# Gated attention with a depthwise-convolution branch over prompt and sample tokens

A Trainium2 kernel in Tile, and a series of changes to it. Each change is traced through the code, then its result is given.

The kernel handles 1024 prompt and 32 sample tokens, splits float32 operands into high and low F32R parts, and projects them with three matmuls per tile accumulated in PSUM. One branch runs a 31-tap depthwise convolution whose taps are drawn from the list `taps` between other work. The attention loop takes 16 heads in four stages each: `most` finds row maxima for the next head, `least` puts them into rows 64 to 67 of `QA`, `weights` exponentiates scores into `PT` and adds them up in `acc`, and `values` multiplies by `V` into `ot`. After each pair of heads `sums` divides `ot` by the summed weights, multiplies by the gate and stores it to `s_o`, while `fill` interleaves gate projections. Dependencies on the tiles order the engines, each tag's `bufs` bounds its live tiles, and `issue_after` adds a few queue-order edges.

## The inputs

The reference program's inputs, by name, type and shape:

~~~text
x_prompt: float32 [1, 1024, 1024]
x_sample: float32 [1, 32, 1024]
cache_k: float32 [1, 1, 512, 16, 64]
cache_v: float32 [1, 1, 512, 16, 64]
cache_logf: float32 [1, 1, 512, 16]
state_conv: float32 [1, 1, 30, 1024]
norm_g: float32 [1, 1024]
w_in: float32 [1, 1024, 9232]
b_f: float32 [1, 16]
q_g: float32 [1, 64]
k_g: float32 [1, 64]
w_dw: float32 [1, 31, 1024]
b_dw: float32 [1, 1024]
ln_g: float32 [1, 1024]
ln_b: float32 [1, 1024]
w_pa: float32 [1, 1024, 1024]
w_pb: float32 [1, 1024, 1024]
w_out: float32 [1, 1024, 1024]
~~~

## The kernel

This version passes the check below. Parts that the changes do not touch are left out, as marked.

~~~python
from contextlib import ExitStack
import numpy as np
import concourse.bass as bass
import concourse.tile as tile
from concourse import mybir
F32 = mybir.dt.float32
F32R = mybir.dt.float32r
BF16 = mybir.dt.bfloat16
AF = mybir.ActivationFunctionType
ALU = mybir.AluOpType
AX = mybir.AxisListType
D = 1024
T = 1024
TS = 32
TT = T + TS
PAST = 512
H = 16
HD = 64
KT = 8
CH = 352
KC = 31
EPS = 1e-6
UW = 30 + T + 30 + TS
CW = T + 30 + TS
LNO = ((0,), (1, 2), (3,), (4, 5), (6,), (7,), ())
LNEXP = "natural_log_exp_and_others"
NFILL = 22
R_U, R_V, R_QK, R_G, R_A = 0.25, 0.17, 0.19, 0.27, 0.12
NWARM = 46
SAT = (2, 6, 10, 14)
SKEYS = PAST + TS
VC = 260
GROUPS = ("ua", "ub", "ga", "ma", "k", "q", "gb", "mb")
OUTW = ("pb", "pa", "out")
WIDX = {(g, f): i * 8 + f for i, g in enumerate(GROUPS + OUTW) for f in range(8)}
V_NG, V_BDW, V_LNG, V_LNB, V_QG, V_KG, V_WDW, V_BF = 0, 8, 16, 24, 32, 33, 34, 282
NV = 298
C_ID, C_CM, C_SM, C_BO, C_KM = 0, 128, 256, 288, 416
NCST = 544
WSP = ((0, 3), (3, 6), (6, 8))
XCH = ((0, 256), (256, 384), (640, 416))
def build(tc, xT, xt, wv, wf, ckT, cv, clT, stT, vec, cst, yT, kT, vO, lfO, cpT, csT):
    nc = tc.nc
    es = ExitStack()
    PS = bass.MemoryType.PSUM
    def pool(name, bufs=1, stack=es, **kw):
        return stack.enter_context(tc.tile_pool(name=name, bufs=bufs, reuse_waits="tile", **kw))
    dram = es.enter_context(tc.tile_pool(name="scr", bufs=1, space=bass.MemoryType.DRAM))
    s_q = dram.tile([2, D, T], F32, name="s_q")
    s_k = dram.tile([2, D, T], F32, name="s_k")
    s_v = dram.tile([8, 128, D], F32, name="s_v")
    s_vs = dram.tile([TS, D], F32, name="s_vs")
    s_aq = dram.tile([H, 8, T], F32, name="s_aq")
    s_ak = dram.tile([H, 8, T], F32, name="s_ak")
    s_cs = dram.tile([H, SKEYS], F32, name="s_cs")
    s_g = {g: dram.tile([8, 128, TT], F32, name=f"s_{g}") for g in ("ma", "mb", "ga", "gb")}
    s_ya = dram.tile([8, 128, TT], F32, name="s_ya")
    s_y = dram.tile([8, 128, TT], F32, name="s_y")
    s_o = dram.tile([8, 128, TT], F32, name="s_o")
    s_m = dram.tile([128, TT], F32, name="s_m")
# ... lines 61 to 63 left out
    mean = lnp.tile([128, TT], F32, name="mean")
    rstd = lnp.tile([128, TT], F32, name="rstd")
    rawp = [wp]
    def f32(ap):
        return ap.bitcast(F32)
    def load_raw(key, offset=2000):
        with tc.high_priority(offset=offset):
            rawp.append(rawp.pop(0))
            raw = rawp[-1].tile([128, KT, 128], F32, name="raw", tag="raw", bufs=1)
            nc.sync.dma_start(raw, wf[WIDX[key]])
        return raw
    def split_w(raw, offset=2000):
        with tc.high_priority(offset=offset):
            wh = wp.tile([128, KT, 128], F32R, name="wh", tag="wh")
            nc.scalar.copy(wh, raw)
            wl = wp.tile([128, KT, 128], F32R, name="wl", tag="wl")
            for k0, k1 in WSP:
                nc.gpsimd.tensor_sub(wl[:, k0:k1, :], raw[:, k0:k1, :], f32(wh[:, k0:k1, :]))
        return wh, wl
    def mms(ps, w, rh, rl, sl, kts=range(KT), first=True, last=True):
        wh, wl = w
        n, N = 0, 3 * len(kts)
        for kt in kts:
            for a, b in ((wh, rh), (wl, rh), (wh, rl)):
                nc.tensor.matmul(ps, a[:, kt, :], b(kt, sl), start=(first and n == 0), stop=(last and n == N - 1))
                n += 1
    def csl(c):
        return slice(c * CH, (c + 1) * CH)
    late = []
    chores = []
    pace = {"tick": 0, "n": 0, "rate": 0.0, "credit": 0.0}
    def later(n, fn):
        pace["n"] += 1
        late.append((pace["tick"] + n, pace["n"], fn))
        late.sort(key=lambda e: e[:2])
# ... lines 99 to 113 left out
    def fetch():
        if plan:
            key = plan.pop(0)
            if not plan:
                rawp[:] = [wp]
            split[key] = split_v(key[1]) if key[0] == "v" else split_w(load_raw(key))
    def steps(key, rh, rl, pspool, evac):
        w = split.pop(key) if key in split else split_w(load_raw(key))
        for c in range(3):
            ps = pspool.tile([128, CH], F32, name="pj", tag="pj")
# ... lines 124 to 133 left out
    def proj(*a):
        for _ in steps(*a):
            pass
    xp = pool("xp")
    xh = xp.tile([128, KT, TT], F32R, name="xh", tag="h")
    xl = xp.tile([128, KT, TT], F32R, name="xl", tag="l")
    X = lambda kt, sl: xh[:, kt, sl]
    XL = lambda kt, sl: xl[:, kt, sl]
    sg = pool("sg")
    def t352(name, bufs):
        return sg.tile([128, CH], F32, name=name, tag=name, bufs=bufs)
# ... lines 145 to 147 left out
    class Banks:
        n = 0
        def tile(self, *a, **k):
            self.n += 1
            return (pq if self.n % 5 == 4 else pjA).tile(*a, **k)
# ... lines 153 to 161 left out
    def pump(n):
        for _ in range(min(n, len(taps))):
            taps.pop(0)()
    PCS = ((0, T, 0), (T + 30, TS, T))
    sides = {}
    def shift_of(y):
        shift = cvp.tile([128, TT], F32, name="shift", bufs=1)
        ones = cvp.tile([128, 128], F32R, name="ones", bufs=1)
        nc.gpsimd.memset(f32(ones), 1.0)
        yr = vp.tile([128, CW], F32R, name="yr", bufs=1)
        nc.scalar.copy(yr, y)
        later(5, lambda: shift_sums(ones, yr, shift))
    def shift_sums(ones, yr, shift):
        with tc.high_priority(offset=3000):
            for c in range(3):
                pm = st.tile([128, 512], F32, name="psh", tag="st")
                for a, b in pieces(c * CH, CH):
                    o = slice(b.start - 30, b.stop - 30)
                    nc.tensor.matmul(pm[:, a], ones, yr[:, o], start=True, stop=True)
                nc.scalar.mul(shift[:, csl(c)], pm[:, :CH], 1.0 / 128)
        nc.sync.dma_start(s_m, shift)
        sides["shift"] = shift
        taps[:0] = sums(0)
    def kept(f, y):
        nc.sync.dma_start(s_y[f, :, :T], y[:, :T])
        nc.sync.dma_start(s_y[f, :, T:], y[:, T + 30:])
    def from_shift(f, y):
        shift = sides["shift"]
        for o, n, a in PCS:
            nc.vector.tensor_sub(y[:, o:o + n], y[:, o:o + n], shift[:, a:a + n])
    def into_sums(f, y):
        for o, n, a in PCS:
            if f == 0:
                nc.vector.tensor_copy(mean[:, a:a + n], y[:, o:o + n])
            else:
                nc.vector.tensor_add(mean[:, a:a + n], mean[:, a:a + n], y[:, o:o + n])
        nc.scalar.activation(y, y, AF.Square)
        eng = nc.vector if f == 6 else nc.gpsimd
        for o, n, a in PCS:
            if f == 0:
                eng.tensor_copy(rstd[:, a:a + n], y[:, o:o + n])
            else:
                eng.tensor_add(rstd[:, a:a + n], rstd[:, a:a + n], y[:, o:o + n])
        if f == 7:
            sides["ready"] = True
    def sums(f):
        return [lambda: from_shift(f, sides["y", f]), lambda: into_sums(f, sides["y", f])]
    def conv_taps(f):
        u = us.pop(f)
        def tap(i):
            w = vec_t[:, V_WDW + f * KC + i:V_WDW + f * KC + i + 1]
            if i == 0:
                y = sides["y", f] = cvt[0].tile([128, CW], F32, name="y", tag="y")
                nc.scalar.activation(y, u[:, 0:CW], AF.Identity, bias=vcol(V_BDW, f), scale=w)
                return 0.1
            y = sides["y", f]
            t = nc.vector.scalar_tensor_tensor(y, u[:, i:i + CW], w, y, op0=ALU.mult, op1=ALU.add)
            if f == 7:
                tc.keep_in_program_order(t)
            if i == KC - 1:
                kept(f, y)
        items = [lambda i=i: tap(i) for i in range(KC)]
        if f == 7:
            taps.extend(pend + items)
            pend.clear()
        else:
            taps.extend(items[:4] + pend + items[4:])
            pend[:] = sums(f) if f else []
    def pieces(o, n):
        if o + n <= T:
            return ((slice(0, n), slice(30 + o, 30 + o + n)),)
        return ((slice(0, T - o), slice(30 + o, 30 + T)), (slice(T - o, n), slice(60 + T, 60 + T + TS)))
    def u_tile(f):
        if f > 2:
            pump(len(taps) - 66)
        u = us[f] = cvt[0].tile([128, UW], F32, name="u", tag="u", bufs=3 if f < 7 else 1)
        nc.gpsimd.memset(u[:, 0:30], 0.0)
        nc.sync.dma_start(u[:, 30 + T:60 + T], stT[f])
        return u
    def u_done(f):
        u = us[f]
        nc.sync.dma_start(cpT[f], u[:, T:T + 30])
        nc.sync.dma_start(csT[f], u[:, 62 + T:62 + T + 30])
        conv_taps(f)
    def u_steps(f, pj):
        u = u_tile(f)
        def ev_ub(c, sl, ps):
            for a, b in pieces(c * CH, CH):
                nc.scalar.copy(u[:, b], ps[:, a])
            if c == 2:
                for b in (slice(30, 30 + T), slice(60 + T, 60 + T + TS)):
                    sides["sigmoid"] = nc.scalar.activation(u[:, b], u[:, b], AF.Sigmoid)
        def ev_ua(c, sl, ps):
            for a, b in pieces(c * CH, CH):
                nc.vector.tensor_mul(u[:, b], ps[:, a], u[:, b])
        for g, ev in (("ub", ev_ub), ("ua", ev_ua)):
            for _ in steps((g, f), X, XL, pj, ev):
                yield
        u_done(f)
    def u_proj(*a, **k):
        for _ in u_steps(*a, **k):
            pass
    xi = ExitStack()
    xip = pool("xip", 1, stack=xi, side="right")
    vec_t = cp.tile([128, NV], F32, name="vec_t")
    cst_t = xip.tile([128, NCST], F32, name="cst_t")
    xtok = {}
    def load_tok(t):
        r = min(128, TT - 128 * t)
        xtok[t] = xip.tile([128, D], F32, name="xtok", tag="xtok", bufs=9)
        if r < 128:
            nc.gpsimd.memset(xtok[t], 0.0)
        nc.sync.dma_start(xtok[t][:r], xt[128 * t:128 * t + r, :])
    order = ExitStack()
    E = mybir.EngineType
    order.enter_context(tc.manual_schedule(engines={E.PE, E.DVE, E.Activation}))
    raws = [xip.tile([128, KT, 128], F32, name="raw0", tag="raw0", bufs=2) for _ in range(2)]
    with tc.high_priority(offset=9000):
# ... lines 280 to 288 left out
        idle = xip.tile([128, CH], F32R, name="idle")
        nc.vector.memset(f32(idle), 0.0)
        warm = tr.tile([128, 512], F32, name="warm", tag="tr")
        for i in range(NWARM):
            nc.tensor.matmul(warm[:, :256], idle[:, :128], idle[:, :256], start=(i == 0), stop=(i == NWARM - 1))
    def vcol(base, f):
        return vec_t[:, base + f:base + f + 1]
    eps_t = cp.tile([128, 1], F32, name="eps_t")
    nc.vector.memset(eps_t, EPS)
    ident = cp.tile([128, 128], F32, name="ident")
    smask = cp.tile([128, TS], F32, name="smask")
    cmask = cp.tile([128, 128], F32, name="cmask")
    kmask = cp.tile([128, 128], F32, name="kmask")
    bones = cp.tile([128, 128], F32R, name="bones", tag="ob")
    qg8 = cp.tile([128, 1], F32, name="qg8")
    qs_t = cp.tile([128, 8, TS], F32, name="qs_t")
    ks_t = cp.tile([128, 8, TS], F32, name="ks_t")
    os_t = cp.tile([128, 8, TS], F32, name="os_t")
    rs9 = cp.tile([128, 9], F32, name="rs9")
    cq = cp.tile([128, 4], F32, name="cq")
    nc.vector.memset(rs9, 1.0)
    nc.scalar.preload_act_table_set(LNEXP)
    def newton(out, v, y):
        nc.vector.tensor_mul(out, y, y)
        nc.vector.scalar_tensor_tensor(out, out, -0.5, v, op0=ALU.mult, op1=ALU.mult)
        nc.vector.scalar_tensor_tensor(out, out, 1.5, y, op0=ALU.add, op1=ALU.mult)
    half = slice(0, D // 2), slice(D // 2, D)
    rows = lambda t: min(128, TT - 128 * t)
    def squares(t, act=True, sl=slice(0, D), acc=None):
        r = rows(t)
        acc = rs9[:r, t:t + 1] if acc is None else acc
        sq = xip.tile([128, D], F32, name="sq", tag="sq", bufs=2)[:r, sl]
        x = xtok[t][:r, sl]
        if act:
            nc.scalar.activation(sq, x, AF.Square, accum_out=acc)
        else:
            nc.vector.scalar_tensor_tensor(sq, x, 1.0, x, op0=ALU.mult, op1=ALU.mult, accum_out=acc)
    def root(t0, nt):
        rs = rs9[:, t0:t0 + nt]
        v, y = [xip.tile([128, 4], F32, name=f"n4{i}", tag=f"n4{i}", bufs=2)[:, :nt] for i in range(2)]
        nc.vector.tensor_scalar(v, rs, 1.0 / D, EPS, op0=ALU.mult, op1=ALU.add)
        nc.scalar.activation(y, v, AF.Ln)
        nc.scalar.activation(y, y, AF.Exp, scale=-0.5)
        return lambda: newton(rs, v, y)
    def scale(t, h, pool=False):
        r = rows(t)
        x, f = xtok[t][:r, half[h]], rs9[:r, t:t + 1]
        if pool:
            nc.gpsimd.tensor_scalar(x, x, f, 1.0, op0=ALU.mult, op1=ALU.mult)
        else:
            nc.vector.tensor_scalar(x, x, f, None, op0=ALU.mult)
    behind = []
    def x_split(c, ws, u, jobs):
        o, n = XCH[c]
        sl = slice(o, o + n)
        pss = [pj.tile([128, 512], F32, name="pj", tag="pj") for _ in range(2)]
# ... lines 345 to 356 left out
        for kt in range(KT):
            pt = tr.tile([128, 512], F32, name="ptx", tag="tr") if kt % 3 == 2 else st.tile([128, 512], F32, name="ptx", tag="st")
# ... lines 359 to 371 left out
    ua0 = xip.tile([128, TT], F32, name="ua0")
    ws0 = [[xip.tile([128, KT, 128], F32R, name=a, tag=a, bufs=2) for a in ("wh0", "wl0")] for _ in range(2)]
    def high(i, p):
        ks = slice(*WSP[p])
        nc.scalar.copy(ws0[i][0][:, ks, :], raws[i][:, ks, :])
    def low(i, p, eng):
        ks = slice(*WSP[p])
        eng.tensor_sub(ws0[i][1][:, ks, :], raws[i][:, ks, :], f32(ws0[i][0][:, ks, :]))
    part = cp.tile([128, 1], F32, name="part")
# ... lines 381 to 394 left out
    def rooted(t0, nt):
        steps_of[t0] = root(t0, nt)
    def consts():
        nc.vector.tensor_copy(smask, cst_t[:, C_SM:C_SM + TS])
        nc.vector.tensor_copy(cmask, cst_t[:, C_CM:C_CM + 128])
        nc.vector.tensor_copy(kmask, cst_t[:, C_KM:C_KM + 128])
        nc.vector.tensor_copy(bones, cst_t[:, C_BO:C_BO + 128])
        nc.vector.tensor_scalar(qg8, vec_t[:, V_QG:V_QG + 1], 0.125, None, op0=ALU.mult)
# ... lines 403 to 408 left out
    V, G = nc.vector, nc.gpsimd
# ... lines 410 to 439 left out
    z = zp.tile([128, 9, H], F32, name="z")
# ... lines 441 to 443 left out
    xsm = vp.tile([128, KT, TS], F32, name="xsm", bufs=1)
    nc.vector.tensor_add(xsm, f32(xh[:, :, T:]), f32(xl[:, :, T:]))
    def split_v(c):
        wh2, wl2, raws2 = [], [], []
        for hf in range(2):
            with tc.high_priority(offset=1500):
                raw = vp.tile([128, 4, VC], F32, name="vraw", tag="vraw", bufs=2)
                nc.sync.dma_start(raw, wv[c, :, hf * 4:hf * 4 + 4, :])
                wh = vp.tile([128, 4, VC], F32R, name="vwh", tag="vwh", bufs=4)
                nc.scalar.copy(wh, raw)
                wl = vp.tile([128, 4, VC], F32R, name="vwl", tag="vwl", bufs=4)
# ... lines 455 to 459 left out
        def running():
            ps = pj.tile([128, 512], F32, name="pjs", tag="pj")
            for n in range(2):
                for j in range(4):
                    nc.tensor.matmul(ps[32 * j:32 * j + 32, :VC], xsm[:, 2 * j + n, :],
                                     raws2[j // 2][:, (2 * j + n) % 4, :], start=(n == 0), stop=(n == 1))
            pace["credit"] -= 1.3
            later(4, lambda: gathered(ps))
        def gathered(ps):
            v4 = vp.tile([TS, 4, VC], F32, name="v4", tag="v4", bufs=1)
            for j in range(4):
                nc.scalar.copy(v4[:, j, :], ps[32 * j:32 * j + 32, :VC])
            vs = vp.tile([TS, VC], F32, name="vs", tag="vs", bufs=1)
            nc.vector.tensor_reduce(vs, v4.rearrange("p j n -> p n j"), axis=AX.X, op=ALU.add)
            nc.vector.tensor_copy(z[:TS, 8, 4 * c:4 * c + 4], vs[:, 256:])
            nc.sync.dma_start(vO[T:, 256 * c:256 * c + 256], vs[:, :256])
            nc.sync.dma_start(s_vs[:, 256 * c:256 * c + 256], vs[:, :256])
# ... lines 477 to 480 left out
    for c in range(4):
# ... lines 482 to 486 left out
            def shifted():
                shift_of(sides["y", 0])
# ... lines 489 to 491 left out
        for t in range(8):
            ps = pj.tile([128, 512], F32, name="pjv", tag="pj")
# ... lines 494 to 503 left out
            vf = vp.tile([128, 256], F32, name="vf", tag="vf", bufs=6)
# ... lines 505 to 510 left out
    NZ = 9 * H
    zf = z.rearrange("p a b -> p (a b)")
    def small(name):
        return fp.tile([128, NZ], F32, name=name, tag=name)
    lf = fp.tile([128, 9, H], F32, name="lf")
    lfs = lf, lf.rearrange("p a b -> p (a b)")
    def log_sigmoid():
        lf, lff = lfs
        az, ee, s2, ac = small("az"), small("ee"), small("s2"), small("ac")
        V = nc.vector
# ... lines 521 to 539 left out
    def forget_sums():
        lfT = fp.tile([H, TT], F32, name="lfT")
        def turned(c):
            pt = tr.tile([128, 512], F32, name="ptr", tag="tr")
            for t in range(4 * c, min(4 * c + 4, 9)):
                r = 128 if t < 8 else TS
                nc.tensor.transpose(pt[:H, (t % 4) * 128:(t % 4) * 128 + r], lf[:r, t, :], ident[:r, :r])
            w = min(512, TT - c * 512)
            chores.append((0.4, lambda: nc.vector.tensor_copy(lfT[:, c * 512:c * 512 + w], pt[:H, :w])))
            if c == 2:
                forget_rows(lfT)
        for c in range(3):
            later(14 * c + 8, lambda c=c: turned(c))
    def forget_rows(lfT):
        on16 = fp.tile([H, T], F32R, name="on16")
        nc.gpsimd.memset(f32(on16), 1.0)
        ls = fp.tile([H, SKEYS], F32, name="ls")
        nc.sync.dma_start(ls[:, :PAST], clT)
        cc = fp.tile([H, T], F32, name="cc")
        csm = fp.tile([H, SKEYS], F32, name="csm")
        ch, cl, nch, ncl = [fp.tile([H, T], F32R, name=n) for n in ("ch", "cl", "nch", "ncl")]
        V = nc.vector
# ... lines 562 to 571 left out
        def out():
            nc.gpsimd.memset(cc, 0.0)
            for dst, rows in ((s_aq, (cc,) * 4 + (on16, on16, ch, cl)), (s_ak, (on16,) * 4 + (nch, ncl, on16, on16))):
                for i, rw in enumerate(rows):
                    nc.sync.dma_start(dst[:, i, :], rw if rw is cc else f32(rw))
            for h in range(H):
                nc.sync.dma_start(cq[32 * (h % 4):32 * (h % 4) + 32, h // 4:h // 4 + 1],
                                  s_cs[h, PAST:].rearrange("(n o) -> n o", o=1))
# ... lines 580 to 582 left out
    def qk(g, f):
        gv, dst, smp = (vec_t[:, V_KG:V_KG + 1], s_k, ks_t) if g == "k" else (qg8, s_q, qs_t)
        qn = tp.tile([128, TT], F32, name="qn", tag="qn")
        def ev(c, sl, ps):
            sqf = tp.tile([128, CH], F32, name="sqf", tag="sqf")
            sqh = tp.tile([128, CH], F32R, name="sqh", tag="sqh", bufs=3)
            sql = tp.tile([128, CH], F32R, name="sql", tag="sql", bufs=3)
            nc.scalar.activation(sqf, ps, AF.Square)
            nc.scalar.copy(sqh, sqf)
            def low():
                nc.vector.tensor_sub(sql, sqf, f32(sqh))
            later(2, low)
            later(11, lambda: root(c, sl, ps, sqh, sql))
        def root(c, sl, ps, sqh, sql):
            pm = st.tile([128, 512], F32, name="pst", tag="st")
            nc.tensor.matmul(pm[:, :CH], bones, sqh, start=True, stop=False)
            nc.tensor.matmul(pm[:, :CH], bones, sql, start=False, stop=True)
            ri = tp.tile([128, CH], F32, name="ri", tag="ri")
            nc.scalar.activation(ri, pm[:, :CH], AF.Ln, bias=eps_t, scale=1.0 / HD)
            nc.scalar.activation(ri, ri, AF.Exp, scale=-0.5)
            def scaled():
                nc.vector.scalar_tensor_tensor(qn[:, sl], ps, gv, ri, op0=ALU.mult, op1=ALU.mult)
                later(6, lambda: out(c))
            later(4, scaled)
        def out(c):
            n = CH if c < 2 else T - 2 * CH
            o = slice(c * CH, c * CH + n)
            qh = tp.tile([128, CH], F32R, name="qh", tag="qh")
            ql = tp.tile([128, CH], F32R, name="ql", tag="ql")
# ... lines 612 to 620 left out
    def tables_again(last="sigmoid"):
        t = nc.scalar.preload_act_table_set(LNEXP)
        tc.add_manual_dep(t.ins, sides[last].ins.name,
                          mybir.DependencyInfo(mybir.DependencyClass.NoSync, mybir.DependencyReason.DATA),
                          reason="tables behind another's")
        sides["tables"] = t
# ... lines 627 to 639 left out
    def gate_steps(g, f, pj):
        def ev(c, sl, ps):
            t = t352("t", 3)
            if g == "ga":
                sides["silu"] = nc.scalar.activation(t, ps, AF.Silu)
            else:
                nc.scalar.copy(t, ps)
            nc.sync.dma_start(s_g[g][f, :, sl], t)
        return steps((g, f), X, XL, pj, ev)
    class Head:
        def __init__(self, h):
            self.h = h
        def load(self):
            h = self.h
            self.q = [hp.tile([n, T], F32R, name=a, tag=a) for a, n in (("QA", 72), ("QB", 128), ("KA", 72),
                                                                        ("KB", 128))]
            QA, QB, KA, KB = self.q
            hs = slice(64 * h, 64 * h + 64)
            nc.sync.dma_start(f32(QA[0:64]), s_q[0, hs, :])
            nc.sync.dma_start(f32(QA[64:72]), s_aq[h])
            nc.sync.dma_start(f32(KA[0:64]), s_k[0, hs, :])
            nc.sync.dma_start(f32(KA[64:72]), s_ak[h])
            nc.sync.dma_start(f32(QB[0:64]), s_q[1, hs, :])
            nc.sync.dma_start(f32(QB[64:128]), s_q[0, hs, :])
            nc.sync.dma_start(f32(KB[0:64]), s_k[0, hs, :])
            nc.sync.dma_start(f32(KB[64:128]), s_k[1, hs, :])
            if h % 2 == 0:
                self.V = heads[h + 1].V = hp.tile([128, 8, 128], F32, name="V", tag="V")
                nc.sync.dma_start(self.V, s_v[:, :, 64 * h:64 * h + 128].rearrange("b t d -> t b d"))
# ... lines 669 to 699 left out
    def filler():
        for n in range(NFILL):
            yield from gate_steps(*fills.pop(0), opening if n < 2 else pq)
    class Opening:
        n = 0
        def tile(self, shape, dt, **k):
            self.n += 1
            if self.n == 2:
                return psT.tile([128, 512], dt, name="pj", tag="T")[:, :CH]
            if self.n == 4:
                return psS.tile([128, 1, 512], dt, name="pj", tag="S1")[:, 0, :CH]
            return pq.tile(shape, dt, **k)
    opening = Opening()
    flow = filler()
    def fill(n):
        for _ in range(n):
            next(flow, None)
    class Sample:
        def __init__(self, g):
            self.g = g
        def load(self):
            g = self.g
            self.kc = kc = ap.tile([128, 2, PAST], F32, name="kc", tag="kc", bufs=1)
            nc.sync.dma_start(kc, ckT[2 * g:2 * g + 2].rearrange("a p n -> p a n"))
            self.vc = vc = ap.tile([128, 4, 256], F32, name="vc", tag="ot")
            nc.sync.dma_start(vc, cv[:, :, 256 * g:256 * g + 256])
            self.pf = pf = ap.tile([128, SKEYS], F32, name="pf", tag="pf", bufs=1)
            for j in range(4):
                nc.sync.dma_start(pf[32 * j:32 * j + 32, :], s_cs[4 * g + j:4 * g + j + 1, :].broadcast_to([32, SKEYS]))
        def scores(self):
            g, kc, pf = self.g, self.kc, self.pf
            ps = [psT.tile([128, 512], F32, name="psR", tag="T") for _ in range(2)]
            for j in range(4):
                rows = slice(64 * (j % 2), 64 * (j % 2) + 64)
                q = qs_t[rows, 2 * g + j // 2, :]
                nc.tensor.matmul(ps[0][32 * j:32 * j + 32, :], q, kc[rows, j // 2, :], start=True, stop=True)
                nc.tensor.matmul(ps[1][32 * j:32 * j + 32, :TS], q, ks_t[rows, 2 * g + j // 2, :],
                                 start=True, stop=True)
            nc.vector.scalar_tensor_tensor(pf[:, :PAST], ps[0], cq[:, g:g + 1], pf[:, :PAST],
                                           op0=ALU.add, op1=ALU.subtract)
            nc.vector.scalar_tensor_tensor(pf[:, PAST:], ps[1][:, :TS], cq[:, g:g + 1], pf[:, PAST:],
                                           op0=ALU.add, op1=ALU.subtract)
            nc.vector.tensor_add(pf[:, PAST:], pf[:, PAST:], smask)
            nm = ap.tile([128, 3], F32, name="nm", tag="nm", bufs=6)
            nc.vector.tensor_reduce(nm[:, 0:1], pf, axis=AX.X, op=ALU.max, negate=True)
            nc.scalar.activation(pf, pf, AF.Exp, bias=nm[:, 0:1], accum_out=nm[:, 1:2])
            nc.vector.reciprocal(nm[:, 2:3], nm[:, 1:2])
            nc.vector.tensor_scalar(pf, pf, nm[:, 2:3], None, op0=ALU.mult)
        def turn(self):
            pf = self.pf
            self.pts = pts = ap.tile([128, 7, 128], F32, name="pts", tag="kc", bufs=1)
            g = self.g
            self.vn = pts[:TS, 5:7, :].rearrange("p a n -> p (a n)")
            nc.sync.dma_start(pts[:TS, 5:7, :], s_vs[:, 256 * g:256 * g + 256].rearrange("p (a n) -> p a n", a=2))
            pt = psT.tile([128, 512], F32, name="ptr2", tag="T")
            for b in range(4):
                nc.tensor.transpose(pt[:, 128 * b:128 * b + 128], pf[:, 128 * b:128 * b + 128], ident)
            nc.scalar.copy(pts[:, 0:4, :], pt.rearrange("p (b q) -> p b q", b=4))
            pt = psT.tile([128, 512], F32, name="ptr2", tag="T")
            nc.tensor.transpose(pt[:TS, :128], pf[:, PAST:], ident)
            nc.scalar.copy(pts[:TS, 4, :], pt[:TS, :128])
        def values(self):
            vc, vn, pts, g = self.vc, self.vn, self.pts, self.g
            po = psT.tile([128, 512], F32, name="po", tag="T")
            for p in range(2):
                for b in range(5):
                    for j in (2 * p, 2 * p + 1):
                        o = po[64 * (j % 2):64 * (j % 2) + 64, 32 * p:32 * p + 32]
                        js, qs = slice(64 * j, 64 * j + 64), slice(32 * j, 32 * j + 32)
                        v, t = (vc[:, b, js], pts[:, b, qs]) if b < 4 else (vn[:, js], pts[:TS, 4, qs])
                        nc.tensor.matmul(o, v, t, start=(b == 0), stop=(b == 4))
            nc.vector.tensor_copy(os_t[:, 2 * g:2 * g + 2, :], po[:, :64].rearrange("p (a n) -> p a n", a=2))
    class Attend:
        def __init__(self, head):
            self.head, self.acc, self.nm = head, {}, {}
        def most(self, i):
            QA, _, KA, _ = self.head.q
            nk = (i + 1) * 128
            nb = 1 if nk <= 512 else 2
            ps = psS.tile([128, nb, 512], F32, name="psS", tag="S" if nb == 2 else "S1")
            w = nk // nb
            for b in range(nb):
                nc.tensor.matmul(ps[:, b, :w], QA[:, i * 128:i * 128 + 128], KA[:, b * w:b * w + w],
                                 start=True, stop=True)
            diag = ps[:, nb - 1, w - 128:w]
            nc.vector.tensor_add(diag, diag, cmask)
            r = i % 4
            if r == 0:
                self.nm[i // 4] = ap.tile([128, 4], F32, name="nm4", tag="nm4", bufs=4)
            nm = self.nm[i // 4]
            nc.vector.tensor_reduce(nm[:, r:r + 1], ps[:, :nb, :w], axis=AX.XY, op=ALU.max, negate=True)
        def least(self, c):
            pt = psT.tile([128, 512], F32, name="pm", tag="T")
            nc.tensor.transpose(pt[:4, :128], self.nm[c], ident)
            nc.vector.tensor_mul(self.head.q[0][64:68, 512 * c:512 * c + 512].rearrange("p (b n) -> p b n", b=4),
                                 pt[:4, :128].unsqueeze(1).broadcast_to([4, 4, 128]),
                                 ident[:4, :4].unsqueeze(2).broadcast_to([4, 4, 128]))
        def weights(self, c, j):
            QA, QB, KA, KB = self.head.q
            ps = psT.tile([128, 512], F32, name="psT", tag="T")
            q0 = max(0, 128 * (j - 4 * c))
            ks, qs = slice(128 * j, 128 * j + 128), slice(512 * c + q0, 512 * c + 512)
            nc.tensor.matmul(ps[:, q0:], KB[:, ks], QB[:, qs], start=True, stop=False)
            nc.tensor.matmul(ps[:, q0:], KA[:, ks], QA[:, qs], start=False, stop=True)
            if j >= 4 * c:
                diag = ps[:, q0:q0 + 128]
                nc.vector.tensor_add(diag, diag, kmask)
            p = PT[c]
            with tc.issue_after(sides["tables"].ins):
                sides['weights'] = nc.scalar.activation(p[:, j, q0:], ps[:, q0:], AF.Exp)
            if j == 1:
                self.acc[c] = ap.tile([128, 512], F32, name="acc", tag=f"acc{c}{self.head.h % 2}", bufs=1)
                nc.gpsimd.tensor_add(self.acc[c], p[:, 0, :], p[:, 1, :])
            elif j:
                a = self.acc[c]
                nc.gpsimd.tensor_add(a[:, q0:], a[:, q0:], p[:, j, q0:])
        def values(self, c):
            e = self.head.h % 2
            V, ot, p = self.head.V, self.head.ot, PT[c]
            hd = slice(64 * e, 64 * e + 64)
            njb = 4 * c + 4
            po = psT.tile([128, 512], F32, name="po", tag="T")
            for j in range(0, njb, 2):
                q0 = 256 if j == njb - 2 else 0
                for o in range(2):
                    nc.tensor.matmul(po[64 * o:64 * o + 64, q0:], V[:, j + o, hd], p[:, j + o, q0:],
                                     start=(j == 0), stop=(j == njb - 2), skip_group_check=True)
            osl = slice(c * 512, c * 512 + 512)
            own = slice(64 * e, 64 * e + 64)
            oth = slice(64 - 64 * e, 128 - 64 * e)
            nc.scalar.copy(ot[own, osl], po[oth, :])
            nc.vector.tensor_add(ot[own, osl], ot[own, osl], po[own, :])
        def sums(self, other):
            four = [(c, e, a.acc[c]) for c in range(2) for e, a in enumerate((other, self))]
            pl = psT.tile([128, 512], F32, name="pl", tag="T")
            for i, (c, e, acc) in enumerate(four):
                nc.tensor.matmul(pl[32 * i:32 * i + 32, :], ones_f[:, 0:32], acc, start=True, stop=True)
            ln = self.acc[0]
            nc.scalar.activation(ln, pl, AF.Ln)
            self.g = ap.tile([128, T], F32, name="ga", tag="kc", bufs=1)
            nc.sync.dma_start(self.g, s_g["ga"][self.head.h // 2, :, :T])
            ot = self.head.ot
            rs = self.acc[1], ap.tile([128, 512], F32, name="rs", tag="rs", bufs=1)
            yield
            for i, (c, e, acc) in enumerate(four):
                for u in range(2):
                    q = 64 * e + 32 * u
                    with tc.issue_after(sides["weights"].ins):
                        nc.scalar.activation(rs[c][q:q + 32, :], ln[32 * i:32 * i + 32, :], AF.Exp, scale=-1.0)
                if e:
                    osl = slice(c * 512, c * 512 + 512)
                    nc.gpsimd.tensor_mul(rs[c], rs[c], self.g[:, osl])
                    nc.vector.tensor_mul(ot[:, osl], ot[:, osl], rs[c])
                yield
            nc.sync.dma_start(s_o[self.head.h // 2, :, :T], ot)
    PT = [ap.tile([128, 4 * n, 512], F32, name=f"pt{n}", bufs=1) for n in (1, 2)]
    for n, pt_ in enumerate(PT):
        for j in range(4 * n, 4 * n + 4, 2):
            nc.gpsimd.memset(pt_[:, j + 1, 128 * (j % 4):128 * (j % 4) + 128], 0.0)
    att = [Attend(h) for h in heads]
    sample = {4 * h + 4: Sample(g) for g, h in enumerate(SAT)}
    def over_channels(acc, put):
        for c in range(3):
            pm = psT.tile([128, 512], F32, name="psn", tag="T")
            nc.tensor.matmul(pm[:, :CH], ones_f, acc[:, csl(c)], start=True, stop=True)
            put(csl(c), pm[:, :CH])
            yield
    def layernorm():
        shift = sides["shift"]
        for _ in range(4):
            yield
        yield from over_channels(mean, lambda sl, ps: nc.scalar.mul(mean[:, sl], ps, 1.0 / D))
        def put(sl, ps):
            t = t352("t", 3)
            nc.scalar.activation(t, mean[:, sl], AF.Square)
            nc.vector.scalar_tensor_tensor(rstd[:, sl], ps, 1.0 / D, t, op0=ALU.mult, op1=ALU.subtract)
            nc.vector.tensor_add(mean[:, sl], mean[:, sl], shift[:, sl])
            nc.vector.tensor_scalar(rstd[:, sl], rstd[:, sl], EPS, None, op0=ALU.add)
        yield from over_channels(rstd, put)
        for c in range(6):
            sl = slice(c * CH // 2, c * CH // 2 + CH // 2)
            v, y = rstd[:, sl], t352("t", 3)[:, :CH // 2]
            nc.scalar.activation(y, v, AF.Ln)
            nc.scalar.activation(y, y, AF.Exp, scale=-0.5)
            yield
            w = t352("t", 3)[:, :CH // 2]
            nc.vector.tensor_copy(w, v)
            newton(v, w, y)
            yield
    ones_f = cp.tile([128, 128], F32, name="ones_f", tag="ob")
    nc.vector.memset(ones_f, 1.0)
    ln = layernorm()
    sides["shift"] = ap.tile([128, TT], F32, name="shift", bufs=1)
    nc.sync.dma_start(sides["shift"], s_m)
    heads[1].load()
    def most(h, *js):
        if h < H:
            for j in js:
                att[h].most(j)
    for j in range(4):
        most(0, j, 4 + j)
        fill(8 if j == 3 else 4)
    att[0].least(0)
    att[0].least(1)
    fill(8)
    norm = iter(())
    for h in range(H):
        a = att[h]
        b = att[h + 1] if h + 1 < H else None
        if h % 2 == 0:
            a.head.ot = b.head.ot = ap.tile([128, T], F32, name="ot", tag="ot", bufs=2)
        for s in range(4):
# ... lines 912 to 914 left out
            if s == 0:
                if h:
                    last = att[h - 1]
                    last.values(0)
                    last.values(1)
                    if h % 2 == 0:
                        norm = last.sums(att[h - 2])
                        next(norm)
                    a.least(1)
                fill(4)
                for j in range(4):
                    a.weights(0, j)
                next(norm, None)
                fill(4)
                next(norm, None)
            elif s == 1:
                if k - 1 in sample:
                    sample[k - 1].scores()
                a.weights(1, 0)
                most(h + 1, 0)
                fill(2)
                a.weights(1, 1)
                most(h + 1, 1)
                most(h + 1, 4)
                next(norm, None)
                fill(2)
                a.weights(1, 2)
                a.weights(1, 3)
                most(h + 1, 2)
                next(norm, None)
                fill(4)
                next(norm, None)
            elif s == 2:
                most(h + 1, 3)
                most(h + 1, 5)
                fill(2)
                if k - 2 in sample:
                    sample[k - 2].turn()
                fill(2)
                a.weights(1, 4)
                a.weights(1, 5)
                most(h + 1, 6)
                fill(2)
                if b:
                    b.least(0)
                fill(2)
            else:
                if k - 3 in sample:
                    sample[k - 3].values()
                fill(4)
                a.weights(1, 6)
                a.weights(1, 7)
                most(h + 1, 7)
                if h + 2 < H:
                    heads[h + 2].load()
                fill(4)
            if "ready" in sides:
                next(ln, None)
                next(ln, None)
    att[-1].values(0)
    att[-1].values(1)
    fill(4)
    for _ in att[-1].sums(att[-2]):
        pass
    for _ in flow:
        pass
    p2.close()
    p3 = ExitStack()
    pj3 = pool("pj3", 7, stack=p3, space=PS)
    pap = pool("pap", 1, stack=p3, side="right")
    ah = pap.tile([128, KT, TT], F32R, name="ah", tag="h")
    al = pap.tile([128, KT, TT], F32R, name="al", tag="l")
    class Banks3:
        n = 0
        def tile(self, *a, **k):
            self.n += 1
            return (pq if self.n % 8 == 0 else pj3).tile(*a, **k)
# ... lines 992 to 995 left out
    def big(name):
        return bg.tile([128, TT], F32, name=name, tag="big")
    gs = sg2.tile([128, 8, TS], F32, name="gs", bufs=1)
    nc.sync.dma_start(gs, s_g["ga"][:, :, T:].rearrange("f p n -> p f n"))
    nc.vector.tensor_mul(os_t, os_t, gs)
    def a_half(f):
        a = big("a3")
        nc.sync.dma_start(a[:, :T], s_o[f, :, :T])
        nc.vector.tensor_copy(a[:, T:], os_t[:, f, :])
        nc.scalar.copy(ah[:, f, :], a)
        nc.vector.tensor_sub(al[:, f, :], a, f32(ah[:, f, :]))
    chl = []
    def ln_out(f):
# ... lines 1009 to 1016 left out
        if not chl:
            chl.append(xp.tile([128, KT, TT], F32R, name="c_h", tag="h"))
            chl.append(xp.tile([128, KT, TT], F32R, name="c_l", tag="l"))
        nc.scalar.copy(chl[0][:, f, :], y)
        nc.gpsimd.tensor_sub(chl[1][:, f, :], y, f32(chl[0][:, f, :]))
    def last_gate():
        for _ in gate_steps(*fills.pop(0), pj3):
            pass
# ... lines 1025 to 1028 left out
    def ln_step(f):
        for g in LNO[f - 1]:
            ln_out(g)
    def outproj(g, rh, rl, mk, between=lambda f: None):
        w = split_w(load_raw((g, 0)))
        pss = [pjC.tile([128, CH], F32, name="pj", tag="pj") for _ in range(3)]
# ... lines 1035 to 1044 left out
    def mk_pa(f):
        sma = [sg2.tile([128, CH], F32, name="sma", tag="sma") for _ in range(3)]
        for c in range(3):
            nc.sync.dma_start(sma[c], s_g["ma"][f, :, csl(c)])
            nc.scalar.activation(sma[c], sma[c], AF.Tanh, scale=0.5)
        def ev(c, sl, ps):
            nc.vector.scalar_tensor_tensor(sma[c], sma[c], 1.0, ps, op0=ALU.add, op1=ALU.mult)
            nc.sync.dma_start(s_ya[f, :, sl], sma[c])
        return ev
    outproj("pa", lambda kt, sl: ah[:, kt, sl], lambda kt, sl: al[:, kt, sl], mk_pa, ln_step)
    ch_, cl_ = chl
    mh = pap.tile([128, KT, TT], F32R, name="mh", tag="h")
    ml = pap.tile([128, KT, TT], F32R, name="ml", tag="l")
# ... lines 1058 to 1063 left out
        def ev(c, sl, ps):
            nc.vector.scalar_tensor_tensor(smb[:, sl], smb[:, sl], 1.0, ps, op0=ALU.add, op1=ALU.mult)
            nc.vector.tensor_add(smb[:, sl], smb[:, sl], ya[:, sl])
            nc.scalar.copy(mh[:, f, sl], smb[:, sl])
            nc.gpsimd.tensor_sub(ml[:, f, sl], smb[:, sl], f32(mh[:, f, sl]))
        return ev
    outproj("pb", lambda kt, sl: ch_[:, kt, sl], lambda kt, sl: cl_[:, kt, sl], mk_pb)
    def mk_out(f):
        xres = big("xres")
        nc.sync.dma_start(xres, xT[:, f, :])
        def ev(c, sl, ps):
            nc.vector.scalar_tensor_tensor(xres[:, sl], ps, 0.5, xres[:, sl], op0=ALU.mult, op1=ALU.add)
            nc.sync.dma_start(yT[f, :, sl], xres[:, sl])
        return ev
# ... lines 1078 to 1080 left out
_SHAPES = {
# ... lines 1082 to 1084 left out
def layouts(x_prompt, x_sample, cache_k, cache_v, cache_logf, state_conv, norm_g, w_in, b_f, q_g, k_g,
# ... lines 1086 to 1091 left out
    W = a["w_in"][0]
    off = {"q": 0, "k": D, "v": 2 * D, "f": 3 * D, "ga": 3 * D + H, "ua": 4 * D + H, "ub": 5 * D + H,
           "gb": 6 * D + H, "ma": 7 * D + H, "mb": 8 * D + H}
    def tiles(w):
        return w.reshape(8, 128, 8, 128).transpose(2, 1, 0, 3)
# ... lines 1097 to 1105 left out
    def cols(v):
        return v.reshape(8, 128).T
    vec = c(np.concatenate([
        cols(a["norm_g"][0]), cols(a["b_dw"][0]), cols(a["ln_g"][0]), cols(a["ln_b"][0]),
        np.tile(a["q_g"][0], 2)[:, None], np.tile(a["k_g"][0], 2)[:, None],
# ... lines 1111 to 1123 left out
def unlayout(o):
    def tok(a):
        return np.asarray(a).reshape(D, TT).T
# ... lines 1127 to 1131 left out
    C = np.ascontiguousarray
# ... lines 1133 to 1137 left out
def kernel(**inputs):
    import concourse.bacc as _bacc
    from concourse.bass_utils import run_bass_kernel_spmd as _run
    nc = _bacc.Bacc("TRN2", target_bir_lowering=False, num_devices=1)
    ins = layouts(**inputs)
    aps = {k: nc.dram_tensor(k, a.shape, F32, kind="ExternalInput").ap() for k, a in ins.items()}
    for k, s in _SHAPES.items():
        aps[k] = nc.dram_tensor(k, s, F32, kind="ExternalOutput").ap()
    with tile.TileContext(nc, schedule_with_timeline_sim=True) as tc:
        build(tc, **aps)
    r = _run(nc, [ins], core_ids=[0])
    return unlayout(r.results[0])
~~~

## The check

Each version is built for the chip and then run in the instruction-level simulator with its race detector on. The run must end, and the outputs must be finite and agree with the reference within bounds. A version can fail by a data race (a PSUM bank conflict among them), a semaphore race, a deadlock, NaN or inf, wrong values, a read of memory that it has not written, or a refusal by the build. The simulator fills memory that was never written with NaN and refuses most reads of bytes that still belong to an earlier tile. Tile gives a tile its slot at its first write; tiles of one tag take their slots in the order in which the code first writes them, while other ready work may be reordered; a deadlock over slots is found when the kernel is built.

## Change 1, to the kernel above

~~~diff
--- before.py
+++ after.py
@@ -806,7 +806,7 @@
                 nc.vector.tensor_add(diag, diag, kmask)
             p = PT[c]
             with tc.issue_after(sides["tables"].ins):
-                sides['weights'] = nc.scalar.activation(p[:, j, q0:], ps[:, q0:], AF.Exp)
+                nc.scalar.activation(p[:, j, q0:], ps[:, q0:], AF.Exp)
             if j == 1:
                 self.acc[c] = ap.tile([128, 512], F32, name="acc", tag=f"acc{c}{self.head.h % 2}", bufs=1)
                 nc.gpsimd.tensor_add(self.acc[c], p[:, 0, :], p[:, 1, :])
@@ -844,8 +844,7 @@
             for i, (c, e, acc) in enumerate(four):
                 for u in range(2):
                     q = 64 * e + 32 * u
-                    with tc.issue_after(sides["weights"].ins):
-                        nc.scalar.activation(rs[c][q:q + 32, :], ln[32 * i:32 * i + 32, :], AF.Exp, scale=-1.0)
+                    nc.scalar.activation(rs[c][q:q + 32, :], ln[32 * i:32 * i + 32, :], AF.Exp, scale=-1.0)
                 if e:
                     osl = slice(c * 512, c * 512 + 512)
                     nc.gpsimd.tensor_mul(rs[c], rs[c], self.g[:, osl])
@@ -931,23 +930,24 @@
                 if k - 1 in sample:
                     sample[k - 1].scores()
                 a.weights(1, 0)
-                most(h + 1, 0)
                 fill(2)
                 a.weights(1, 1)
-                most(h + 1, 1)
+                most(h + 1, 0)
                 most(h + 1, 4)
                 next(norm, None)
                 fill(2)
                 a.weights(1, 2)
-                a.weights(1, 3)
+                most(h + 1, 1)
+                fill(2)
                 most(h + 1, 2)
                 next(norm, None)
-                fill(4)
+                fill(2)
                 next(norm, None)
             elif s == 2:
-                most(h + 1, 3)
+                a.weights(1, 3)
                 most(h + 1, 5)
                 fill(2)
+                most(h + 1, 3)
                 if k - 2 in sample:
                     sample[k - 2].turn()
                 fill(2)
~~~

The change removes the `issue_after` edge on the exponentials in `sums`, and reorders the next head's `most` calls against `a.weights(1, 3)` and the fills. Two things are to be checked: whether all four columns of `nm[0]` are written before `b.least(0)` transposes them, and whether the exponentials in `sums` still follow the Ln into `ln` with a table set holding Exp active.

`most` writes one column, `nm[:, r:r + 1]` with `r = i % 4`, of the tile kept under `i // 4`, so `nm[0]` is filled by i = 0 to 3. Stage 1 now calls `most` with 0, 4, 1, 2; stage 2 calls it with 5, 3, 6, and `b.least(0)` comes after that. Calls 0 and 4 precede the others of their groups, so each tile exists in time. The transpose reads all four columns and waits for the four reduces. `a.weights(1, 3)` still adds into `acc[1]` between j = 2 and j = 4.

In `sums`, the Ln writes all 128 rows of `ln`, and each of the eight exponentials reads 32 of them. That read after write orders them; the removed edge only queued them behind a weights exponential. `LNEXP` is `natural_log_exp_and_others`, which the Trainium skill's "ScalarE: Activation LUTs" lists with exp and ln, adding that the compiler back end places any load an activation needs. Advances of `norm` within the even head stay at 1 + 2 + 3 = 6, enough for five yields and the `s_o` DMA.

Verdict: it passes the check.

Result: the version passed the check.

## Change 2, on top of change 1

~~~diff
--- before.py
+++ after.py
@@ -840,7 +840,6 @@
             nc.sync.dma_start(self.g, s_g["ga"][self.head.h // 2, :, :T])
             ot = self.head.ot
             rs = self.acc[1], ap.tile([128, 512], F32, name="rs", tag="rs", bufs=1)
-            yield
             for i, (c, e, acc) in enumerate(four):
                 for u in range(2):
                     q = 64 * e + 32 * u
@@ -849,7 +848,6 @@
                     osl = slice(c * 512, c * 512 + 512)
                     nc.gpsimd.tensor_mul(rs[c], rs[c], self.g[:, osl])
                     nc.vector.tensor_mul(ot[:, osl], ot[:, osl], rs[c])
-                yield
             nc.sync.dma_start(s_o[self.head.h // 2, :, :T], ot)
     PT = [ap.tile([128, 4 * n, 512], F32, name=f"pt{n}", bufs=1) for n in (1, 2)]
     for n, pt_ in enumerate(PT):
@@ -901,7 +899,6 @@
     att[0].least(0)
     att[0].least(1)
     fill(8)
-    norm = iter(())
     for h in range(H):
         a = att[h]
         b = att[h + 1] if h + 1 < H else None
@@ -917,15 +914,12 @@
                     last.values(0)
                     last.values(1)
                     if h % 2 == 0:
-                        norm = last.sums(att[h - 2])
-                        next(norm)
+                        last.sums(att[h - 2])
                     a.least(1)
                 fill(4)
                 for j in range(4):
                     a.weights(0, j)
-                next(norm, None)
                 fill(4)
-                next(norm, None)
             elif s == 1:
                 if k - 1 in sample:
                     sample[k - 1].scores()
@@ -934,15 +928,12 @@
                 a.weights(1, 1)
                 most(h + 1, 0)
                 most(h + 1, 4)
-                next(norm, None)
                 fill(2)
                 a.weights(1, 2)
                 most(h + 1, 1)
                 fill(2)
                 most(h + 1, 2)
-                next(norm, None)
                 fill(2)
-                next(norm, None)
             elif s == 2:
                 a.weights(1, 3)
                 most(h + 1, 5)
@@ -961,21 +952,19 @@
             else:
                 if k - 3 in sample:
                     sample[k - 3].values()
-                fill(4)
                 a.weights(1, 6)
                 a.weights(1, 7)
                 most(h + 1, 7)
                 if h + 2 < H:
                     heads[h + 2].load()
-                fill(4)
+                fill(8)
             if "ready" in sides:
                 next(ln, None)
                 next(ln, None)
     att[-1].values(0)
     att[-1].values(1)
     fill(4)
-    for _ in att[-1].sums(att[-2]):
-        pass
+    att[-1].sums(att[-2])
     for _ in flow:
         pass
     p2.close()
~~~

The change turns `sums` from a generator advanced through `norm` into a plain function run at its call, and gathers two fills into one. Two things are to be checked: whether `ln` and `rs[0]`, placed in `self.acc[0]` and `self.acc[1]`, are written only after the `pl` matmuls have read those sums, and whether the single `kc` slot passes between `Sample` and `self.g` without a circular wait.

Four matmuls write 32 rows of `pl` each, from rows 0, 32, 64 and 96, and read the four sums, `self.acc[0]` and `self.acc[1]` among them. `nc.scalar.activation(ln, pl, AF.Ln)` reads all 128 rows of `pl`, so it overwrites `self.acc[0]` after all four. The exponentials into `rs[0]`, which is `self.acc[1]`, read `ln` and so follow the Ln. Both sums have been read before either is overwritten.

Tag `kc` has `bufs=1` and serves `kc`, `pts` and `self.g`. The `sample` keys are 12, 28, 44 and 60, which at four stages a head belong to heads 3, 7, 11 and 15. There `scores` reads `kc` last, then `turn` takes the slot for `pts`, and `values` reads that last in stage 3. `self.g` is first written where it was before, since its DMA stood ahead of the first `yield`. Its two gpsimd readers now stand in the same call, in stage 0 of an even head or after the loop, and need only earlier lines. The slot passes on without a circle, and every call reaches its `s_o` DMA.

Verdict: it passes the check.

Result: the version passed the check.

## Change 3, on top of change 1

~~~diff
--- before.py
+++ after.py
@@ -934,15 +934,13 @@
                 a.weights(1, 1)
                 most(h + 1, 0)
                 most(h + 1, 4)
-                next(norm, None)
                 fill(2)
                 a.weights(1, 2)
                 most(h + 1, 1)
+                a.values(0)
                 fill(2)
                 most(h + 1, 2)
-                next(norm, None)
                 fill(2)
-                next(norm, None)
             elif s == 2:
                 a.weights(1, 3)
                 most(h + 1, 5)
~~~

The change drops the three `next(norm, None)` calls in stage 1 and adds a call to `a.values(0)` there. Two things are to be checked: whether each `sums` generator is advanced through its `s_o` DMA before `norm` is replaced, and whether `a.values(0)`, also called as `last.values(0)` for the next head, leaves `ot` correct with its `ot` slot available at the earlier first write.

`sums` yields once after `rs` and once at the end of each of its four passes, five times in all. `nc.sync.dma_start(s_o[self.head.h // 2, :, :T], ot)` stands behind the fifth yield, so only a sixth advance reaches it. For each even h from 2 to 14, `next(norm)` advances the new generator once, stage 0 of head h twice, and stage 0 of head h + 1 twice. Stage 1 now advances it zero times. The count is 1 + 2 + 2 = 5; then head h + 2 replaces `norm`, or the loop ends. The DMA is never issued for `s_o[0]` to `s_o[6]`; only the last pair is run to its end by the `for` after the loop.

The second `values(0)` finds `PT[0]` unchanged, since the next head's `weights(0, j)` comes after `last.values(0)`. Its copy overwrites `ot` before its add, so the values repeat. Tag `ot` has two slots and also serves `vc`: in stage 1 of heads 2, 6, 10 and 14 the previous pair's tile and `vc` hold both, so the new one waits for the last use of the previous pair's tile in `sums`, which needs nothing of the new one; in the other even heads the new one has a slot. `values` does not write `s_o`.

`a_half(f)` then loads `s_o[f, :, :T]` for f = 0 to 6 from bytes never written, which the simulator holds as NaN.

Verdict: it produces NaN or inf.

Result: the version produced NaN or inf.

~~~text
NonfiniteError: s_o_70 has 131072 nan elements, 100%
~~~
